# A change to a kernel

A Trainium2 kernel in Tile. Each change is traced through the code before it is run; then its result is given, and at the end why.

## The inputs

From the reference program:

~~~python
D_MODEL = 1024
BATCH = 1
SEQ = 512
DEPTH = 1
D_CONV = D_MODEL // 2
CONV_W = 3
D_RWKV = D_MODEL // 2
HEAD_SIZE = 64
N_HEADS = D_RWKV // HEAD_SIZE
DECAY_LORA = 64
ICLR_LORA = 64
GATE_LORA = 128
GN_EPS = 64e-5
D_FF = 2816
RMS_EPS = 1e-6
COLS_A = 3 * D_CONV
COLS_B = 3 * D_RWKV + DECAY_LORA + ICLR_LORA + GATE_LORA
COLS_G = 2 * D_MODEL
COLS_IN = COLS_A + COLS_B + COLS_G
SPLIT_B = [D_RWKV, 2 * D_RWKV, 3 * D_RWKV, 3 * D_RWKV + DECAY_LORA, 3 * D_RWKV + DECAY_LORA + ICLR_LORA]
_first_inputs = first_inputs
_narrow_inputs = first_inputs
DEPTH_2 = 2
GRID_W = 64
MIX_WIDTH = 2 * D_MODEL
FOURIER_WIDTH = MIX_WIDTH // 2
N_FOURIER_GROUPS = 4
FOURIER_GROUP = FOURIER_WIDTH // N_FOURIER_GROUPS
ATTN_WIDTH = MIX_WIDTH - FOURIER_WIDTH
HEAD_DIM = 128
N_Q_HEADS = ATTN_WIDTH // HEAD_DIM
N_KV_HEADS = 2
Q_PER_KV = N_Q_HEADS // N_KV_HEADS
KV_WIDTH = N_KV_HEADS * HEAD_DIM
Q_BLOCK = 128
ROPE_THETA = 10000.0
ROPE_AXIS_DIM = HEAD_DIM // 2
N_RNN_BLOCKS = 16
def setup_inputs(seed=0):
    out = dict(first_inputs(seed))
    for name, value in second_inputs(seed + 1).items():
        if name != "x":
            out[name + "_2"] = value
    return out
def setup_inputs(seed=0):
    import zlib
    import numpy as np
    out = dict(_drawn_inputs(seed))
    spreads = {}
    factors = {'even_norm_2': 8.0,
     'even_w_in_2': 5.885,
     'fourier_w_2': 5.977,
     'q_gain_2': 8.0,
     'k_gain_2': 8.0,
     'even_w_out_2': 5.898,
     'odd_norm_2': 64.0,
     'odd_w_in_2': 26.776,
     'conv_w_2': 27.6,
     'conv_b_2': 64.0,
     'gate_a_w_2': 64.0,
     'gate_a_b_2': 64.0,
     'gate_x_w_2': 60.144,
     'gate_x_b_2': 64.0,
     'rglru_lambda_2': 64.0,
     'odd_w_out_2': 26.592,
     'final_norm_2': 8.091}
    for name, (base, spread) in spreads.items():
        noise = np.random.default_rng([zlib.crc32(name.encode()), seed]).standard_normal(out[name].shape)
        drawn = base * np.exp(spread * noise) if base else spread * noise
        out[name] = __import__('jax').numpy.asarray(drawn.astype(out[name].dtype))
    for name, factor in factors.items():
        out[name] = (out[name] * factor).astype(out[name].dtype)
    return out
~~~

## The kernel

This version passes the check below. Parts that the changes do not touch are left out, as marked.

~~~python
import heapq
import numpy as np
import concourse.bass as bass
import concourse.tile as tile
from concourse import mybir
F32 = mybir.dt.float32
F32R = mybir.dt.float32r
AF = mybir.ActivationFunctionType
ALU = mybir.AluOpType
AX = mybir.AxisListType
# ... lines 11 to 21 stand in the diff
    ("ffn1_norm", 8), ("mix_norm", 8), ("ffn2_norm", 8), ("final_norm", 8),
    ("even_norm_2", 8), ("odd_norm_2", 8), ("final_norm_2", 8),
    ("mu_b", 14), ("conv_w", 12), ("w0", 4), ("a0", 4), ("k_k", 4), ("k_a", 4),
    ("r_k", 4), ("ln_x_w", 4), ("ln_x_b", 4),
    ("conv_w_2", 64), ("conv_b_2", 16), ("gate_a_b_2", 32), ("gate_x_b_2", 32),
# ... lines 27 to 33 left out
def _vec_cols(a):
    return np.ascontiguousarray(a).reshape(-1, 128).T
def _groups(w, kt, nc):
    k, n = w.shape
    return np.ascontiguousarray(
# ... lines 39 to 50 stand in the diff
    c = np.zeros((128, _NC), np.float64)
    p = np.arange(128)[:, None]
    q = np.arange(128)[None, :]
    same = (p // 64) == (q // 64)
    m = {
# ... lines 56 to 69 stand in the diff
    c[:, _COFF["reset"]:_COFF["reset"] + 512] = (np.arange(512) % 64 != 0)[None, :]
    return c.astype(np.float32)
def _rope_block():
    t = np.arange(512)
    row = (t // 64).astype(np.float32)
    col = (t % 64).astype(np.float32)
    inv = (np.float32(10000.0) ** (-np.arange(0, 64, 2, dtype=np.float32) / np.float32(64))).astype(np.float32)
    ar = (row[:, None] * inv[None]).astype(np.float32).astype(np.float64)
    ac = (col[:, None] * inv[None]).astype(np.float32).astype(np.float64)
    c = np.concatenate([np.cos(ar), np.cos(ar), np.cos(ac), np.cos(ac)], 1)
    s = np.concatenate([-np.sin(ar), np.sin(ar), -np.sin(ac), np.sin(ac)], 1)
    o = np.stack([c, s]).reshape(2, 4, 128, 128).transpose(2, 0, 1, 3)
    return np.ascontiguousarray(o).astype(np.float32)
def _dft1_block():
    c = np.arange(256)
    j = np.arange(256)
    ang = 2 * np.pi * ((c[:, None] * np.where(j < 129, j, j - 128)[None]) % 256) / 256
    t = np.where((j < 129)[None], np.cos(ang), np.sin(ang))
    return np.ascontiguousarray(t.reshape(2, 128, 256).transpose(1, 0, 2)).astype(np.float32)
def _dft2_block():
    s = np.arange(256)
    j = np.arange(256)
    sc = 1.0 / np.sqrt(512.0 * 256.0)
    out = np.zeros((2, 2, 256, 256))
# ... lines 94 to 97 left out
    out = out.reshape(2, 2, 2, 128, 256).transpose(3, 0, 1, 2, 4)
    return np.ascontiguousarray(out).astype(np.float32)
def layout(i):
    f = lambda n: np.asarray(i[n], dtype=np.float32)
    o = {}
    o["xT"] = np.ascontiguousarray(f("x")[0].T).reshape(8, 128, 512).transpose(1, 0, 2).copy()
    o["vec"] = np.ascontiguousarray(np.concatenate([_vec_cols(f(n)) for n, _ in _VECS], 1))
    o["cst"] = _const_block()
    for n in ("ffn1", "ffn2"):
        o[n + "_g"] = _groups(f(n + "_w_gate")[0], 8, 128)
        o[n + "_u"] = _groups(f(n + "_w_up")[0], 8, 128)
        wd = f(n + "_w_down")[0]
        o[n + "_d0"] = _down_groups(wd, 0, 8)
# ... lines 111 to 118 stand in the diff
    ei = f("even_w_in_2")[0]
    o["e_f"] = _groups(np.ascontiguousarray(ei[:, 0:2048]), 8, 128)
    o["e_qkv"] = _groups(np.ascontiguousarray(ei[:, 2048:3584]), 8, 256).reshape(6, 128, 2, 4, 256)
    o["e_ag"] = _groups(np.ascontiguousarray(ei[:, 3584:4608]), 8, 128)
    fw = f("fourier_w_2")[0]
    lowr = fw[:, 0:128]
    high = fw[:, [128] + list(range(255, 128, -1))]
    o["fw"] = np.ascontiguousarray(np.stack([lowr, high], 0).transpose(2, 0, 1, 3))
    qk = np.stack([f("q_gain_2")[0], f("k_gain_2")[0]], 0)
    o["qkg"] = np.ascontiguousarray(np.broadcast_to(qk[None], (128, 2, 128)))
# ... lines 129 to 135 left out
    gw = np.stack([f("gate_a_w_2")[0], f("gate_x_w_2")[0]], 0)
    gw = gw.reshape(4, 8, 2, 128, 128).transpose(1, 3, 2, 0, 4)
    o["gw"] = np.ascontiguousarray(gw)
# ... lines 139 to 142 left out
class Op:
    __slots__ = ("seq", "eng", "fn", "args", "kw", "cost", "lat", "prio", "deps", "succ", "nd",
                 "ready", "start", "end", "table", "ins", "touch", "__dict__")
def _mask(ap):
# ... lines 147 to 152 left out
    off = int(ap.offset)
# ... lines 154 to 157 left out
    for st, cnt in dims[1:]:
        if cnt == 1 or st == 0:
            continue
        if abs(st) == 1 and g > 1:
            lo = min(0, st * (cnt - 1))
            new = set()
            for q in pos:
                a = q + lo
# ... lines 166 to 168 left out
        else:
            pos = {q + st * i for q in pos for i in range(cnt)}
# ... lines 171 to 176 left out
class Rec:
# ... lines 178 to 187 left out
        self.near, self.wait = 400, 3000.0
# ... lines 189 to 191 left out
    def tile(self, ap, tag, slots, whole=False):
        self.tag[ap.tensor.name] = (tag, whole)
        self.size[tag] = slots
        return ap
    def add(self, eng, fn, args, kw, alts=()):
# ... lines 197 to 207 left out
        deps = {}
        touch = []
        for aps, wr in ((ins, False), (outs, True)):
            for ap in aps:
                nm, p0, p1, m = _mask(ap)
                if nm in self.tag and self.tag[nm][1]:
                    p0, p1, m = 0, 128, -1
# ... lines 215 to 223 left out
        o.deps = list(deps.values())
# ... lines 225 to 238 left out
    def copy(self, out, in_, engs=("scalar", "vector")):
        f = {"scalar": "copy", "vector": "tensor_copy"}
        a = [(e, f[e], (out, in_), {}) for e in engs]
        return self.add(*a[0], alts=a[1:])
    def tt(self, out, a, b, op, engs=("vector", "gpsimd")):
        l = [(e, "tensor_tensor", (out, a, b, op), {}) for e in engs]
        return self.add(*l[0], alts=l[1:])
    def schedule(self, hold=2000.0):
# ... lines 247 to 262 left out
        use = {t: np.zeros(n + 1, np.int32) for t in self.size}
        for nm, u in uses.items():
# ... lines 265 to 276 left out
        at = {e: 0.0 for e in engs}
# ... lines 278 to 289 left out
        mode, clock, win, loads = None, 0.5, 0, {}
# ... lines 291 to 316 left out
        while len(order) < n or ends:
            freed = False
            while ends and ends[0][0] <= now:
                _, _, o = heapq.heappop(ends)
# ... lines 321 to 326 left out
            while soon and soon[0][0] <= now:
                _, _, e, o = heapq.heappop(soon)
# ... lines 329 to 470 left out
        after = mybir.DependencyInfo(mybir.DependencyClass.NoSync, mybir.DependencyReason.DATA)
# ... lines 472 to 488 left out
    for st, cnt in reversed(list(ap.ap)[1:]):
# ... lines 490 to 500 left out
def _cost(o, outs, ins):
# ... lines 502 to 504 left out
    if o.eng == "tensor":
        if o.fn == "matmul":
            m = _elems(ins[0])
            k = int(ins[0].shape[0])
            up = lambda i: 32 if i <= 32 else 64 if i <= 64 else 128
# ... lines 510 to 543 left out
class Net:
    def __init__(self, tc, a, ctx, wbufs=(3, 4, 4), slots=76):
        self.tc, self.a = tc, a
        self.nc = self.rec = Rec(tc.nc)
        self.cp = ctx.enter_context(tc.tile_pool(name="cst", bufs=1))
        self.wp = ctx.enter_context(tc.tile_pool(name="wgt", bufs=1))
        self.wbufs = dict(zip(("raw", "wh", "wl"), wbufs))
        self.tp = ctx.enter_context(tc.tile_pool(name="act", bufs=1))
        self.sp = ctx.enter_context(tc.tile_pool(name="small", bufs=4))
        self.pm = ctx.enter_context(tc.tile_pool(name="pmm", bufs=8, space=PSUM))
        self.dp = ctx.enter_context(tc.tile_pool(name="dram", bufs=1, space=bass.MemoryType.DRAM))
# ... lines 555 to 559 left out
        self.cst = self.cp.tile([128, _NC], F32, name="cst")
# ... lines 561 to 563 left out
        nc.sync.dma_start(out=self.cst, in_=a["cst"])
        self.ident = self.c("ident")
        self.cr = {}
        for m in ("ones", "bones"):
            self.cr[m] = self.cp.tile([128, 128], F32R, name="r" + m)
            nc.vector.tensor_copy(self.cr[m], self.c(m))
        self.eps6 = self.cst[:, _COFF["eps"]:_COFF["eps"] + 1]
        self.epsg = self.cst[:, _COFF["eps"] + 1:_COFF["eps"] + 2]
        self.one = self.cst[:, _COFF["eps"] + 3:_COFF["eps"] + 4]
    def c(self, n, w=128):
        return self.cst[:, _COFF[n]:_COFF[n] + w]
# ... lines 575 to 577 left out
    def nm(self, p):
        self.n += 1
        return f"{p}{self.n}"
    def T(self, dt=F32, shape=(128, 512), p="t"):
        return self.rec.tile(self.tp.tile(list(shape), dt, tag="t", name=self.nm(p), bufs=self.slots),
                             "t", self.slots)
    def sm(self, n, tag=None, bufs=None):
        tag, bufs = tag or f"s{n}", bufs or 8
        return self.rec.tile(self.sp.tile([128, n], F32, tag=tag, name=self.nm("s"), bufs=bufs), tag, bufs)
    def P(self, shape=(128, 512)):
        return self.rec.tile(self.pm.tile(list(shape), F32, tag="m", name=self.nm("pm")), "m", 8, True)
    def W(self, shape=(128, 512)):
        return self.rec.tile(self.pm.tile(list(shape), F32, tag="m", name=self.nm("pw")), "m", 8, True)
    def wt(self, shape, dt, tag):
        n = self.wbufs[tag]
        return self.rec.tile(self.wp.tile(list(shape), dt, tag=tag, name=self.nm(tag), bufs=n), tag, n)
    def run(self):
# ... lines 595 to 602 stand in the diff
            o = self.nc.sync.dma_start(out=self.x[k], in_=ap[:, k])
            if after is not None:
                o.deps.append(after)
    def store_x(self):
        t = self.dp.tile([128, 8, 512], F32, name=self.nm("xd"))
# ... lines 608 to 610 left out
    def wload(self, ap, shape):
        nc = self.nc
        raw = self.wt(shape, F32, "raw")
        nc.sync.dma_start(out=raw, in_=ap)
        h = self.wt(shape, F32R, "wh")
        l = self.wt(shape, F32R, "wl")
        nc.copy(h, raw)
        nc.vector.tensor_tensor(l, raw, h.bitcast(F32), ALU.subtract)
        return h, l
    def group(self, name, g):
# ... lines 621 to 623 left out
        return self.wload(ap[g], ap.shape[1:])
    def wload_low(self, ap, low, shape):
        nc = self.nc
        raw = self.wt(shape, F32, "raw")
        nc.sync.dma_start(out=raw, in_=ap)
# ... lines 629 to 631 left out
        nc.copy(h, raw)
        return h, l
    def put_low(self, n):
        for name, g in self.later[:n]:
            ap = self.a[name]
            self.rec.bias = self.behind
            _, l = self.wload(ap[g], ap.shape[1:])
            t = self.dp.tile(list(ap.shape[1:]), F32, name=self.nm("low"))
            self.nc.sync.dma_start(out=t, in_=l.bitcast(F32))
            self.rec.bias = 0
            self.low[name, g] = t
        self.later = self.later[n:]
    def group_tm(self, g):
        return [self.wload(self.a["e_qkv"][g][:, i], (128, 4, 256)) for i in range(2)]
    def mm3(self, out, wh, wl, xh, xl, start, stop):
        nc = self.nc
        nc.tensor.matmul(out, wh, xh, start=start, stop=False)
        nc.tensor.matmul(out, wh, xl, start=False, stop=False)
        nc.tensor.matmul(out, wl, xh, start=False, stop=stop)
    def gemm(self, out, w, xs, m=0, start=True, stop=True):
        h, l = w
        n = len(xs)
        for k, (xh, xl) in enumerate(xs):
            self.mm3(out, h[:, k, m * 128:(m + 1) * 128], l[:, k, m * 128:(m + 1) * 128], xh, xl,
                     start and k == 0, stop and k == n - 1)
    def split(self, src, dt_shape=(128, 512)):
        h = self.T(F32R, dt_shape, "h")
        l = self.T(F32R, dt_shape, "l")
        self.nc.copy(h, src)
        self.nc.vector.tensor_tensor(l, src, h.bitcast(F32), ALU.subtract)
        return h, l
# ... lines 663 to 701 left out
        self.rec.bias = self.late
# ... lines 703 to 705 left out
        self.rec.bias = 0
        return xs, rstd
    def ffn(self, n):
# ... lines 709 to 711 left out
        for ch, nk in enumerate((8, 8, 6)):
            hs = []
            for gi in range(g0, g0 + nk):
                wg = self.group(n + "_g", gi)
                pg = self.P()
                self.gemm(pg, wg, xs)
# ... lines 718 to 721 left out
                nc.vector.tensor_tensor(t, pg, rstd, ALU.mult)
# ... lines 723 to 726 left out
                hs.append(self.split(u))
# ... lines 728 to 730 left out
            for m in range(8):
                wd = self.group(f"{n}_d{ch}", m)
# ... lines 733 to 736 left out
                if ch < 2:
# ... lines 738 to 755 left out
    def _mixer(self):
        nc = self.nc
        V, G, A, PE = nc.vector, nc.gpsimd, nc.scalar, nc.tensor
# ... lines 759 to 764 left out
        lo = {}
        for t in (24, 25):
            lo[t] = self._shifted(t, self._w_in(t))
        tw = lo[24]
        A.activation(tw[0:64], tw[0:64], AF.Tanh)
        self.tw = self.split(tw)
# ... lines 771 to 784 stand in the diff
            c = self.T()
            V.tensor_tensor(c, self._w_in(4 + j), self.rstd, ALU.mult)
            u = self.T()
            V.tensor_tensor(u, self._w_in(8 + j), self.rstd, ALU.mult)
            nc.tt(c, c, u, ALU.mult)
# ... lines 790 to 795 left out
            nc.tt(o, o, b, ALU.mult)
            ya.append(self.split(o))
# ... lines 798 to 823 left out
        self.pair_out(*p.pop(0))
# ... lines 825 to 827 left out
        self.pair_out(*p.pop(1))
        p[3] = pair(3)
        out_a(2)
        self.pair_out(*p.pop(2))
        out_a(3)
        gates(1, 5)
        self.pair_out(*p.pop(3))
        gates(5, 8)
        ms = []
        for h in range(4):
            w = self.group("w_out_b", h)
            for m in range(2):
# ... lines 840 to 843 left out
                G.tensor_tensor(gb[i], gb[i], ga[i], ALU.add)
                ms.append(self.split(gb[i]))
        self.load_x(xd, self.rec.ops[-1])
# ... lines 847 to 849 left out
            self.gemm(ps, w, ms)
            V.tensor_tensor(self.x[g], self.x[g], ps, ALU.add)
    def pair(self, j, rF, kF, vF):
        nc = self.nc
# ... lines 854 to 871 stand in the diff
        V.tensor_tensor_scan(cs, self.cst[:, _COFF["reset"]:_COFF["reset"] + 512], sw, 0.0, op0=ALU.mult, op1=ALU.add)
        csm = self.T()
        V.tensor_tensor(ch(csm), ch(cs), ch(cs)[:, :, 31:32].to_broadcast([128, 8, 64]), ALU.subtract)
        F = self.sm(8)
        V.tensor_copy(F[:, 7:8], csm[:, 511:512])
        V.tensor_tensor(F[:, 0:7].unsqueeze(2), ch(csm)[:, 0:7, 63:64], ch(cs)[:, 1:8, 31:32], ALU.add)
        G.tensor_tensor(sw, csm, sw, ALU.subtract)
        A.activation(sw, sw, AF.Exp, scale=KAPPA)
        eR = self.T()
        A.activation(eR, csm, AF.Exp, scale=KAPPA)
        A.activation(csm, csm, AF.Exp, scale=-KAPPA)
        eB = csm
        A.activation(F, F, AF.Exp, scale=KAPPA)
        q = self.T()
        A.activation(q, kF, AF.Square, scale=v("k_k", j))
        ss = self.P()
        self.fold(ss, "bones", q)
# ... lines 889 to 893 left out
        AR = [self.T(shape=(128, 2, 2, 128), p="ar") for _ in range(2)]
        BK = [self.T(shape=(128, 2, 2, 128), p="bk") for _ in range(2)]
        tv = lambda t, h: t[:, 256 * h:256 * h + 256].rearrange("p (a i) -> p a i", a=2)
        for h in range(2):
            V.scalar_tensor_tensor(AR[h][:, :, 0], tv(rn, h), -1.0, tv(sw, h), op0=ALU.mult, op1=ALU.mult)
            G.tensor_tensor(AR[h][:, :, 1], tv(rF, h), tv(eR, h), ALU.mult)
        V.tensor_tensor(rn, rn, ic, ALU.mult)
        for h in range(2):
            V.tensor_tensor(BK[h][:, :, 0], tv(rn, h), tv(eB, h), ALU.mult)
        V.tensor_scalar(ic, ic, v("k_a", j), self.oka[:, j:j + 1], op0=ALU.mult, op1=ALU.add)
        G.tensor_tensor(kF, kF, ic, ALU.mult)
        for h in range(2):
            G.tensor_tensor(BK[h][:, :, 1], tv(kF, h), tv(eB, h), ALU.mult)
        V.scalar_tensor_tensor(rF, rF, v("r_k", j), kF, op0=ALU.mult, op1=ALU.mult)
        pb = self.P()
# ... lines 909 to 918 stand in the diff
        ch = lambda t: t.rearrange("p (c i) -> p c i", c=8)
        BH = [self.T(p="bh"), self.T(p="kh")]
        for i in range(2):
            for h in range(2):
                G.tensor_tensor(BH[i][:, 256 * h:256 * h + 256].rearrange("p (a c i) -> p a c i", a=2, c=2),
                                BK[h][:, :, i].rearrange("p a (c i) -> p a c i", c=2),
                                F[:, 4 * h:4 * h + 4].rearrange("p (a c) -> p a c", a=2).unsqueeze(3)
                                .to_broadcast([128, 2, 2, 64]), ALU.mult)
        dF = self.T(p="dF")
        G.tensor_tensor(ch(dF), self.c("i64", 64).unsqueeze(1).to_broadcast([128, 8, 64]),
                        F.unsqueeze(2).to_broadcast([128, 8, 64]), ALU.mult)
        pv = self.W((128, 4, 128))
        for t in range(4):
# ... lines 932 to 975 stand in the diff
        V.tensor_scalar(s8, s8, 1.0 / 64, None, op0=ALU.mult)
        yc = self.T(shape=(128, 8, 64), p="yc")
        V.tensor_tensor(yc, yv, s8.unsqueeze(2).to_broadcast([128, 8, 64]), ALU.subtract)
        y2 = self.T(shape=(128, 8, 64), p="y2")
        A.activation(y2, yc, AF.Square)
        v8 = self.sm(8)
        V.tensor_reduce(v8, y2, axis=AX.X, op=ALU.add)
        V.tensor_scalar(v8, v8, 1.0 / 64, 64e-5, op0=ALU.mult, op1=ALU.add)
        r8 = self.sm(8)
        A.activation(r8, v8, AF.Sqrt)
# ... lines 986 to 991 left out
        V.tensor_tensor(yc, yc, r8.unsqueeze(2).to_broadcast([128, 8, 64]), ALU.mult)
        pt = self.W((128, 4, 128))
        yt = yc.rearrange("p (a h) i -> p a (h i)", h=2)
        for t in range(4):
            PE.transpose(pt[:, t], yt[:, t], self.ident)
        o = self.T(p="yo")
        V.tensor_scalar(o, pt.rearrange("p a i -> p (a i)"), v("ln_x_w", j), v("ln_x_b", j), op0=ALU.mult, op1=ALU.add)
        G.tensor_tensor(o, o, bon, ALU.add)
        G.tensor_tensor(o, o, gF, ALU.mult)
# ... lines 1001 to 1126 stand in the diff
        nc = self.nc
        V, G, A, PE = nc.vector, nc.gpsimd, nc.scalar, nc.tensor
        x = self.x
        g12 = self.sp.tile([128, 8], F32, tag="g12", name="g12", bufs=1)
        o1, o2 = _VOFF["final_norm"], _VOFF["even_norm_2"]
# ... lines 1132 to 1143 left out
        pt = self.W((128, 4, 128))
        for t in range(4):
            PE.transpose(pt[:, t], rstd[:, t * 128:(t + 1) * 128], self.ident)
# ... lines 1147 to 1152 left out
        d1h, d1l = self.split(d1, (128, 2, 256))
        d2h, d2l = [], []
        for tr in range(2):
            d2r = self.wt((128, 2, 2, 256), F32, "raw")
            nc.sync.dma_start(out=d2r, in_=self.a["dft2"][:, tr])
            hl = [self.split(d2r[:, e], (128, 2, 256)) for e in range(2)]
            d2h.append([h for h, _ in hl])
            d2l.append([l for _, l in hl])
        fw = []
        for gp in range(2):
            fwr = self.wt((128, 2, 2, 256), F32, "raw")
            nc.sync.dma_start(out=fwr, in_=self.a["fw"][:, :, 2 * gp:2 * gp + 2])
            gs = slice(0, 2)
            p = self.T(shape=(128, 2, 256))
            m = self.T(shape=(128, 2, 256))
            G.tensor_tensor(p, fwr[:, 0, gs], fwr[:, 1, gs], ALU.add)
            G.tensor_tensor(m, fwr[:, 1, gs], fwr[:, 0, gs], ALU.subtract)
# ... lines 1170 to 1173 left out
        for g in range(4):
            fs = []
            for m in range(2):
# ... lines 1177 to 1181 left out
                fs.append(self.split(f))
            pp = []
            for tp in range(2):
                ps = self.P((128, 2, 256))
                for tt in range(2):
                    sl = slice((2 * tp + tt) * 128, (2 * tp + tt) * 128 + 128)
# ... lines 1188 to 1207 left out
            pq = seq(c2, 1)
# ... lines 1209 to 1216 left out
            for m in range(2):
                wg = self.group("e_f", 8 + 2 * g + m)
                pg = self.P()
                self.gemm(pg, wg, xs)
                sg = self.T()
# ... lines 1222 to 1297 left out
        for tp in range(2):
# ... lines 1299 to 1301 left out
        vT = []
        for tp in range(2):
# ... lines 1304 to 1310 left out
        at = []
        for g in range(4):
            qt, cq = rot(g, qtab)
            V.tensor_scalar(cq, cq, 128.0 ** -0.5, None, op0=ALU.mult)
            for hh in range(2):
# ... lines 1316 to 1318 left out
                pa = self.P()
# ... lines 1320 to 1325 left out
                for tp in range(2):
                    pts = [self.W((128, 2, 2, 128)) for _ in range(2)]
                    for tt in range(2):
                        t = 2 * tp + tt
                        sl = slice(t * 128, t * 128 + 128)
# ... lines 1331 to 1334 left out
                        cc = cq[:, 2 * t + hh:2 * t + hh + 1]
# ... lines 1336 to 1353 left out
    def gemm_tm(self, out, w, xs, t):
        sl = slice(t * 128, t * 128 + 128)
# ... lines 1356 to 1359 left out
    def odd(self):
        nc = self.nc
        V, G, A, PE = nc.vector, nc.gpsimd, nc.scalar, nc.tensor
# ... lines 1363 to 1367 left out
        ng, ab, z, z2, sr, c8, n8, n16 = [t32(n) for n in ("ng", "ab", "z", "z2", "sr", "c8", "n8", "n16")]
        V.tensor_scalar(ng, lam, -1.0, None, op0=ALU.mult)
        V.tensor_tensor(ab, lam, ng, ALU.max)
        A.activation(ab, ab, AF.Exp, scale=-1.0)
        V.tensor_scalar(z, ab, 2.0, None, op0=ALU.add)
# ... lines 1373 to 1380 left out
        V.tensor_scalar(sr, sr, 16.0, None, op0=ALU.mult)
        V.tensor_scalar(ng, ng, 0.0, 8.0, op0=ALU.max, op1=ALU.mult)
# ... lines 1383 to 1455 left out
        def out(ys):
# ... lines 1457 to 1460 left out
            for hf in range(2):
                sl = slice(256 * hf, 256 * hf + 256)
# ... lines 1463 to 1485 left out
    def last_norm(self, hf):
        nc = self.nc
        V, G, A, PE = nc.vector, nc.gpsimd, nc.scalar, nc.tensor
# ... lines 1489 to 1500 left out
        on = self.c("ones")
# ... lines 1502 to 1563 left out
~~~

## The check

Each version is built for the chip and then run in the instruction-level simulator with its race detector on. The run must end, and the outputs must be finite and agree with the reference within bounds. A version can fail by a data race, a semaphore race, a deadlock, NaN or inf, wrong values, a read of memory that it has not written, or a refusal by the build. The simulator fills memory that was never written with NaN and refuses most reads of bytes that still belong to an earlier tile. Tile gives a tile its slot at its first write; tiles of one tag take their slots in the order in which the code first writes them, while other ready work may be reordered; a deadlock over slots is found when the kernel is built.

## Change 1, to the kernel above

~~~diff
--- before.py
+++ after.py
@@ -11,11 +11,11 @@
 PSUM = bass.MemoryType.PSUM
 S = 512
 D = 1024
-_PI = 128 * 128 + 128
-def _mats(t, tp):
-    return bass.AP(tensor=t.tensor, offset=t.offset + 4 * tp * _PI, ap=[[128, 128], [_PI, 4], [1, 128]])
+_CH = 64 * 64 + 64
+def _mats(t, c):
+    return bass.AP(tensor=t.tensor, offset=t.offset + c * _CH, ap=[[64, 64], [2 * _CH, 8], [1, 64]])
 def _diag(t, r0, nr):
-    return bass.AP(tensor=t.tensor, offset=t.offset + r0 * 128, ap=[[32 * 128 + 32, 32], [128, nr], [1, 32]])
+    return bass.AP(tensor=t.tensor, offset=t.offset + r0 * 64, ap=[[16 * 64 + 16, 64], [64, nr], [1, 16]])
 KT = 8
 KAPPA = -0.6065306597126334
 _VECS = [
@@ -39,12 +39,14 @@
         w.reshape(kt, 128, n // nc, nc).transpose(2, 1, 0, 3))
 def _down_groups(w, k0, nk, nc=128):
     return _groups(np.ascontiguousarray(w[k0 * 128:(k0 + nk) * 128]), nk, nc)
-_CST = ["ident", "ones", "bones", "mS", "mST"]
+_CST = ["ident", "ones", "bones"]
 _COFF = {n: i * 128 for i, n in enumerate(_CST)}
 _COFF["i64"] = len(_CST) * 128
 _COFF["mI"] = _COFF["i64"] + 64
-_COFF["e32"] = _COFF["mI"] + 64
-_COFF["eps"] = _COFF["e32"] + 256
+_COFF["mST"] = _COFF["mI"] + 64
+_COFF["m16"] = _COFF["mST"] + 64
+_COFF["e16"] = _COFF["m16"] + 64
+_COFF["eps"] = _COFF["e16"] + 128
 _COFF["reset"] = _COFF["eps"] + 4
 _NC = _COFF["reset"] + 512
 def _const_block():
@@ -56,14 +58,15 @@
         "ident": p == q,
         "ones": np.ones((128, 128)),
         "bones": same,
-        "mS": same & (p < q),
-        "mST": same & (q < p),
     }
     for n in _CST:
         c[:, _COFF[n]:_COFF[n] + 128] = m[n]
     c[:, _COFF["i64"]:_COFF["i64"] + 64] = (p % 64) == np.arange(64)[None, :]
     c[:, _COFF["mI"]:_COFF["mI"] + 64] = (p % 64) <= np.arange(64)[None, :]
-    c[:, _COFF["e32"]:_COFF["e32"] + 256] = np.repeat(np.eye(32).reshape(4, 256), 32, 0)
+    w = np.arange(64)[None, :]
+    c[:, _COFF["mST"]:_COFF["mST"] + 64] = w < p % 64
+    c[:, _COFF["m16"]:_COFF["m16"] + 64] = (w // 32 == p % 64 // 32) & (w % 32 < 16) & (p % 32 >= 16)
+    c[:, _COFF["e16"]:_COFF["e16"] + 128] = np.repeat(np.eye(16).reshape(2, 128), 64, 0)
     c[:, _COFF["eps"]] = 1e-6
     c[:, _COFF["eps"] + 1] = 64e-5
     c[:, _COFF["eps"] + 3] = 1.0
@@ -111,8 +114,9 @@
         o[n + "_d1"] = _down_groups(wd, 8, 8)
         o[n + "_d2"] = _down_groups(wd, 16, 6)
     o["w_in"] = _groups(f("w_in")[0], 8, 128)
-    lo = np.stack([np.concatenate([f("w_decay_up")[0], f("w_iclr_up")[0]], 0), f("w_gate_up")[0]], 1)
-    o["lora"] = np.ascontiguousarray(lo)
+    z = np.zeros((64, 512), np.float32)
+    lo = [np.concatenate([f("w_decay_up")[0], z], 0), np.concatenate([z, f("w_iclr_up")[0]], 0), f("w_gate_up")[0]]
+    o["lora"] = np.ascontiguousarray(np.stack(lo, 0))
     o["w_out_a"] = _groups(f("w_out_a")[0], 4, 256)
     o["w_out_b"] = _groups(f("w_out_b")[0], 4, 256)
     o["w_o"] = _groups(f("w_o")[0], 8, 128)
@@ -595,8 +599,7 @@
         self.rec.schedule()
         self.rec.emit(self.tc)
     def D(self, p):
-        t = self.rec.tile(self.dp.tile([8, _PI], F32, name=self.nm(p)), "dram", 99, True)
-        return t
+        return self.rec.tile(self.dp.tile([16, _CH], F32, name=self.nm(p)), "dram", 99, True)
     def load_x(self, ap, after=None):
         self.x = [self.T(p="x") for _ in range(KT)]
         for k in range(KT):
@@ -771,14 +774,18 @@
         sg = self.T()
         A.activation(sg, lo[25], AF.Sigmoid)
         self.sg = self.split(sg)
-        self.lw = self.wload(self.a["lora"], (128, 2, 512))
-        zero = self.T(shape=(128, 4, 128), p="z")
+        self.lw = []
+        for i in range(3):
+            raw = self.T()
+            nc.sync.dma_start(out=raw, in_=self.a["lora"][i])
+            self.lw.append(self.split(raw))
+        zero = self.T(shape=(128, 8, 64), p="z")
         G.memset(zero, 0.0)
         self.dab = [self.D("dab") for _ in range(2)]
         self.dtt = [self.D("dtt") for _ in range(2)]
         for i in range(2):
-            for tp in range(2):
-                nc.sync.dma_start(out=_mats(self.dtt[i], tp), in_=zero)
+            for c in range(2):
+                nc.sync.dma_start(out=_mats(self.dtt[i], c), in_=zero[64 * c:64 * c + 64])
         self.ys = []
         ya, ga, gb = [], [], []
         def conv(j):
@@ -854,18 +861,18 @@
         V, G, A, PE = nc.vector, nc.gpsimd, nc.scalar, nc.tensor
         v = self.v
         ch = lambda t: t.rearrange("p (c i) -> p c i", c=8)
-        lwh, lwl = self.lw
         cols = slice(j * 128, j * 128 + 128)
         pw = self.P()
-        self.mm3(pw, lwh[0:64, 0, cols], lwl[0:64, 0, cols], self.tw[0][0:64], self.tw[1][0:64], True, True)
+        lw = [[t[:, cols] for t in hl] for hl in self.lw]
+        self.mm3(pw, *lw[0], *self.tw, True, True)
         sw = self.T()
         A.activation(sw, pw, AF.Sigmoid, bias=v("w0", j))
         pa = self.P()
-        self.mm3(pa, lwh[64:128, 0, cols], lwl[64:128, 0, cols], self.tw[0][64:128], self.tw[1][64:128], True, True)
+        self.mm3(pa, *lw[1], *self.tw, True, True)
         ic = self.T()
         A.activation(ic, pa, AF.Sigmoid, bias=v("a0", j))
         pg = self.P()
-        self.mm3(pg, lwh[:, 1, cols], lwl[:, 1, cols], self.sg[0], self.sg[1], True, True)
+        self.mm3(pg, *lw[2], *self.sg, True, True)
         gF = self.T(p="g")
         A.copy(gF, pg)
         cs = self.T()
@@ -909,10 +916,10 @@
         self.fold(pb, "bones", rF)
         bon = self.T(p="bon")
         V.tensor_tensor(bon, vF, pb, ALU.mult)
-        ab = [self.chunk_ab(AR[tp], BK[tp]) for tp in range(2)]
-        TTs = self.inverse32(ab, j)
-        return j, AR, BK, F, vF, ab, TTs, bon, gF
-    def pair_out(self, j, AR, BK, F, vF, ab, TTs, bon, gF):
+        ab = self.chunk_ab(AR, BK)
+        TT = self.inverse16(ab, j)
+        return j, AR, BK, F, vF, ab, TT, bon, gF
+    def pair_out(self, j, AR, BK, F, vF, ab, TT, bon, gF):
         nc = self.nc
         V, G, A, PE = nc.vector, nc.gpsimd, nc.scalar, nc.tensor
         v = self.v
@@ -932,44 +939,32 @@
             PE.transpose(pv[:, t], vF[:, t * 128:(t + 1) * 128], self.ident)
         vT = self.T(shape=(128, 4, 128), p="vT")
         A.copy(vT, pv)
-        zb = [self.T(shape=(128, 4, 128), p="zb") for _ in range(2)]
-        for z in zb:
-            G.memset(z, 0.0)
-        zc = lambda c: zb[c // 4][:, c % 4]
-        st = []
-        for tp in range(2):
-            st.append(self.batch(AR[tp], BK[tp], BH, dF, vT, tp, ab[tp], TTs[tp]))
-        for tp in range(2):
-            MT, N, _, _ = st[tp]
-            for c in range(4):
-                cc = 4 * tp + c
-                if cc == 7:
-                    break
-                if cc == 0:
-                    for hh in range(2):
-                        r = slice(hh * 64, hh * 64 + 64)
-                        A.copy(zc(1)[r, r], N[r, 0])
-                    continue
-                pz = self.W((128, 64))
-                for hh in range(2):
-                    r = slice(hh * 64, hh * 64 + 64)
-                    PE.matmul(pz[r], MT[r, c], zc(cc)[r, r], start=True, stop=True)
-                for hh in range(2):
-                    r = slice(hh * 64, hh * 64 + 64)
-                    V.tensor_tensor(zc(cc + 1)[r, r], pz[r], N[r, c], ALU.add)
+        st = self.batch(AR, BK, BH, dF, vT, ab, TT)
         py = self.W((128, 4, 128))
-        for tp in range(2):
-            _, _, QG, Rh = st[tp]
-            for tt in range(2):
-                t = 2 * tp + tt
+        for t in range(4):
+            for hh in range(2):
                 for c in range(2):
                     r = slice(c * 64, c * 64 + 64)
-                    last = t == 0 and c == 0
-                    for hh in range(2):
-                        PE.matmul(py[r, t, hh * 64:hh * 64 + 64], QG[hh][r, 1, tt, 0:64],
-                                  vT[r, t, hh * 64:hh * 64 + 64], start=hh == 0, stop=last and hh == 1)
-                    if not last:
-                        PE.matmul(py[r, t], Rh[:, tt, c * 64:c * 64 + 64], zc(2 * t + c), start=False, stop=True)
+                    PE.matmul(py[r, t, hh * 64:hh * 64 + 64], st[t // 2][2][hh][r, 1, t % 2, 0:64],
+                              vT[r, t, hh * 64:hh * 64 + 64], start=t == 0 and hh == 0, stop=False)
+        zb = self.T(shape=(128, 8, 64), p="zb")
+        for cc in range(7):
+            MT, N, _, _ = st[cc // 4]
+            c = cc % 4
+            if cc == 0:
+                A.copy(zb[:, 1], N[:, 0])
+                continue
+            pz = self.W((128, 64))
+            for hh in range(2):
+                r = slice(hh * 64, hh * 64 + 64)
+                PE.matmul(pz[r], MT[r, c], zb[r, cc], start=True, stop=True)
+            V.tensor_tensor(zb[:, cc + 1], pz, N[:, c], ALU.add)
+        for cc in range(1, 8):
+            t, c = cc // 2, cc % 2
+            for hh in range(2):
+                r = slice(hh * 64, hh * 64 + 64)
+                PE.matmul(py[c * 64:c * 64 + 64, t, hh * 64:hh * 64 + 64], st[t // 2][3][r, t % 2, c * 64:c * 64 + 64],
+                          zb[r, cc], start=False, stop=True)
         yv = py.rearrange("p a (h i) -> p (a h) i", h=2)
         s8 = self.sm(8)
         V.tensor_reduce(s8, yv, axis=AX.X, op=ALU.add)
@@ -1001,126 +996,152 @@
         self.ys.append(self.split(o))
     def chunk_ab(self, AR, BK):
         V, PE = self.nc.vector, self.nc.tensor
-        X = [self.W((128, 2, 128)) for _ in range(2)]
-        for tt in range(2):
-            for hh in range(2):
-                r = slice(hh * 64, hh * 64 + 64)
-                PE.matmul(X[hh][:, tt], BK[r, tt, 0], AR[r, tt, 0], start=True, stop=True)
-        ab = self.T(shape=(128, 4, 128), p="ab")
-        b2 = lambda m: m.unsqueeze(1).to_broadcast([128, 2, 128])
-        for hh in range(2):
-            V.tensor_tensor(ab[:, 2 * hh:2 * hh + 2], X[hh], b2(self.c("mS")), ALU.mult)
+        X = self.W((128, 8, 64))
+        for tp in range(2):
+            for tt in range(2):
+                for hh in range(2):
+                    for cc in range(2):
+                        r, k = slice(hh * 64, hh * 64 + 64), slice(cc * 64, cc * 64 + 64)
+                        PE.matmul(X[k, 4 * tp + 2 * hh + tt], AR[tp][r, tt, 0, k], BK[tp][r, tt, 0, k], start=True, stop=True)
+        ab = self.T(shape=(128, 8, 64), p="ab")
+        V.tensor_tensor(ab, X, self.c("mST", 64).unsqueeze(1).to_broadcast([128, 8, 64]), ALU.mult)
         return ab
-    def inverse32(self, ab, j):
+    def inverse16(self, ab, j):
         nc = self.nc
         V = nc.vector
         dab, dtt = self.dab[j % 2], self.dtt[j % 2]
+        for c in range(2):
+            nc.sync.dma_start(out=_mats(dab, c), in_=ab[64 * c:64 * c + 64])
+        n = self.T(p="n16")[:, 0:256].rearrange("p (t k) -> p t k", t=16)
+        for g in range(2):
+            nc.sync.dma_start(out=n[64 * g:64 * g + 64], in_=_diag(dab, 0, 16))
+        V.memset(n.rearrange("p t k -> p (t k)")[:, 0:256:17], 1.0)
+        uq = self.T(p="u16")
+        U = uq[:, 0:128].rearrange("p (r t) -> p r t", r=8)
+        q = uq[:, 128:256]
+        V.tensor_copy(U, self.c("e16").rearrange("p (r t) -> p r t", r=8))
+        for t in range(1, 16):
+            p = q[:, 0:8 * t + 8].rearrange("p (r k) -> p r k", r=8)
+            V.tensor_tensor(p, U[:, :, 0:t + 1], n[:, t:t + 1, 0:t + 1].to_broadcast([128, 8, t + 1]), ALU.mult)
+            V.tensor_reduce(U[:, :, t:t + 1].rearrange("p r o -> p (r o)"), p, axis=AX.X, op=ALU.add)
+        for g in range(2):
+            nc.sync.dma_start(out=_diag(dtt, 8 * g, 8), in_=U[64 * g:64 * g + 64])
+        t = self.T(shape=(128, 8, 64), p="TT")
+        for c in range(2):
+            nc.sync.dma_start(out=t[64 * c:64 * c + 64], in_=_mats(dtt, c))
+        return t
+    def inverse64(self, ab, TT):
+        nc = self.nc
+        V, A, PE = nc.vector, nc.scalar, nc.tensor
+        f = lambda t: t.rearrange("p m i -> p (m i)")
+        a16 = self.T(shape=(128, 8, 64), p="a16")
+        nc.tt(a16, ab, self.c("m16", 64).unsqueeze(1).to_broadcast([128, 8, 64]), ALU.mult)
+        for lvl in range(2):
+            b = ab if lvl else a16
+            T = self.T(shape=(128, 8, 64), p="TN")
+            V.transpose(out=f(T), in_=f(TT))
+            p1 = self.W((128, 8, 64))
+            for m in range(8):
+                for c in range(2):
+                    k = slice(64 * c, 64 * c + 64)
+                    PE.matmul(p1[k, m], b[k, m], TT[k, m], start=True, stop=True)
+            x1 = self.T(shape=(128, 8, 64), p="XT")
+            A.copy(x1, p1)
+            p2 = self.W((128, 8, 64))
+            for m in range(8):
+                for c in range(2):
+                    k = slice(64 * c, 64 * c + 64)
+                    PE.matmul(p2[k, m], x1[k, m], T[k, m], start=True, stop=True)
+            if lvl:
+                for h in (0, 64):
+                    V.tensor_tensor(T[h + 32:h + 64, :, 0:32], T[h + 32:h + 64, :, 0:32], p2[h + 32:h + 64, :, 0:32], ALU.add)
+            else:
+                V.tensor_tensor(T, T, p2, ALU.add)
+                TT = self.T(shape=(128, 8, 64), p="TT")
+                V.transpose(out=f(TT), in_=f(T))
+        return T
+    def batch(self, AR, BK, BH, dF, vT, ab, TT):
+        nc = self.nc
+        V, G, A, PE = nc.vector, nc.gpsimd, nc.scalar, nc.tensor
+        q4 = [(hh, cc) for hh, cc in ((0, 0), (1, 1), (0, 1), (1, 0))]
+        sl = lambda i: slice(i * 64, i * 64 + 64)
+        mI = self.c("mI", 64).unsqueeze(1).to_broadcast([128, 4, 64])
+        mST = self.c("mST", 64).unsqueeze(1).to_broadcast([128, 4, 64])
+        RR = [[self.T(shape=(128, 2, 2, 128), p="R") for _ in range(2)] for _ in range(2)]
+        ak, aT = [], []
         for tp in range(2):
-            nc.sync.dma_start(out=_mats(dab, tp), in_=ab[tp])
-        N = []
-        for i in range(2):
-            n = self.T(shape=(128, 16, 32), p="n32")
-            for g in range(4):
-                nc.sync.dma_start(out=n[32 * g:32 * g + 32], in_=_diag(dab, 16 * i, 16))
-            V.memset(n.rearrange("p k t -> p (k t)")[:, 16 * i:16 * i + 33 * 15 + 1:33], 1.0)
-            N.append(n)
-        U = self.T(p="u32")[:, 0:256].rearrange("p (r t) -> p r t", r=8)
-        q = self.T(p="q32")
-        V.tensor_copy(U, self.cst[:, _COFF["e32"]:_COFF["e32"] + 256].rearrange("p (r t) -> p r t", r=8))
-        for t in range(1, 32):
-            p = q[:, 0:8 * t + 8].rearrange("p (r k) -> p r k", r=8)
-            for i in range(2):
-                k0, k1 = 16 * i, min(t + 1, 16 * i + 16)
-                if k0 < k1:
-                    V.tensor_tensor(p[:, :, k0:k1], U[:, :, k0:k1],
-                                    N[i][:, 0:k1 - k0, t:t + 1].rearrange("p k o -> p o k").to_broadcast([128, 8, k1 - k0]),
-                                    ALU.mult)
-            V.tensor_reduce(U[:, :, t:t + 1].rearrange("p r o -> p (r o)"), p, axis=AX.X, op=ALU.add)
-        for g in range(4):
-            nc.sync.dma_start(out=_diag(dtt, 8 * g, 8), in_=U[32 * g:32 * g + 32])
-        out = []
+            x = self.W((128, 2, 4, 64))
+            for tt in range(2):
+                for i in range(2):
+                    for hh, cc in q4:
+                        PE.matmul(x[sl(cc), hh, 2 * i + tt], BK[tp][sl(hh), tt, i, sl(cc)], AR[tp][sl(hh), tt, 1, sl(cc)],
+                                  start=True, stop=True)
+            y = self.W((128, 4, 64))
+            for tt in range(2):
+                for hh, cc in q4:
+                    PE.matmul(y[sl(cc), 2 * hh + tt], AR[tp][sl(hh), tt, 0, sl(cc)], BK[tp][sl(hh), tt, 1, sl(cc)],
+                              start=True, stop=True)
+            for hh in range(2):
+                V.tensor_tensor(RR[tp][hh].rearrange("p i t s -> p (i t) s")[:, :, 0:64], x[:, hh], mI, ALU.mult)
+            t = self.T(p="ak")[:, 0:256].rearrange("p (q s) -> p q s", q=4)
+            V.tensor_tensor(t, y, mST, ALU.mult)
+            ak.append(t)
         for tp in range(2):
-            t = self.T(shape=(128, 4, 128), p="TT")
-            nc.sync.dma_start(out=t, in_=_mats(dtt, tp))
-            out.append(t)
-        return out
-    def batch(self, AR, BK, BH, dF, vT, tp, ab, TT):
-        nc = self.nc
-        V, G, A, PE = nc.vector, nc.gpsimd, nc.scalar, nc.tensor
-        c = self.c
-        b4 = lambda m: m.unsqueeze(1).to_broadcast([128, 4, 128])
-        b2 = lambda m: m.unsqueeze(1).to_broadcast([128, 2, 128])
-        ak = self.T(shape=(128, 4, 128), p="ak")
-        RR = [self.T(shape=(128, 2, 2, 128), p="R") for _ in range(2)]
-        mI = c("mI", 64).unsqueeze(1).to_broadcast([128, 4, 64])
-        for hh in range(2):
-            px = self.W((128, 512))
-            x = px[:, 0:256].rearrange("p (i t s) -> p i t s", i=2, t=2)
-            y = px[:, 256:512].rearrange("p (t s) -> p t s", t=2)
-            r = slice(hh * 64, hh * 64 + 64)
+            pa = self.W((128, 2, 128))
+            pb = self.W((128, 2, 2, 128))
             for tt in range(2):
-                for cc in range(2):
-                    k = slice(cc * 64, cc * 64 + 64)
-                    for i in range(2):
-                        PE.matmul(x[k, i, tt], BK[r, tt, i, k], AR[r, tt, 1, k], start=True, stop=True)
-                PE.matmul(y[:, tt], AR[r, tt, 0], BK[r, tt, 1], start=True, stop=True)
-            V.tensor_tensor(RR[hh].rearrange("p i t s -> p (i t) s")[:, :, 0:64],
-                            x.rearrange("p i t s -> p (i t) s"), mI, ALU.mult)
-            V.tensor_tensor(ak[:, 2 * hh:2 * hh + 2], y, b2(c("mST")), ALU.mult)
-        pa = self.W((128, 2, 128))
-        pb = self.W((128, 2, 2, 128))
-        for tt in range(2):
-            t = 2 * tp + tt
-            PE.transpose(pa[:, tt], AR[:, tt, 0], self.ident)
-            for i in range(2):
-                PE.transpose(pb[:, i, tt], BH[i][:, t * 128:(t + 1) * 128], self.ident)
-        aTRh = self.T(shape=(128, 2, 2, 128), p="aT")
-        aT, Rh = aTRh[:, 0], aTRh[:, 1]
-        A.copy(aT, pa)
-        for hh in range(2):
-            A.copy(RR[hh][:, :, :, 64:128], pb[:, :, :, hh * 64:hh * 64 + 64])
-        T = self.T(shape=(128, 4, 128), p="TN")
-        V.transpose(out=T.rearrange("p a i -> p (a i)"), in_=TT.rearrange("p a i -> p (a i)"))
-        p1 = self.W((128, 4, 32))
-        p2 = self.W((128, 4, 32))
-        x1 = self.T(p="XT")[:, 0:128].rearrange("p (q i) -> p q i", q=4)
-        for b in (0, 64):
-            lo, up = slice(b, b + 32), slice(b + 32, b + 64)
-            for q in range(4):
-                PE.matmul(p1[up, q], ab[lo, q, up], T[lo, q, lo], start=True, stop=True)
-            A.copy(x1[up], p1[up])
-        for b in (0, 64):
-            lo, up = slice(b, b + 32), slice(b + 32, b + 64)
-            for q in range(4):
-                PE.matmul(p2[up, q], TT[up, q, up], x1[up, q], start=True, stop=True)
-            V.tensor_tensor(T[up, :, lo], T[up, :, lo], p2[up], ALU.add)
-        for hh in range(2):
-            pd = self.W((128, 2, 128))
-            for tt in range(2):
-                PE.matmul(pd[:, tt], T[:, 2 * hh + tt], RR[hh][:, 0, tt], start=True, stop=True)
-            A.copy(RR[hh][:, 0], pd)
-        for hh in range(2):
-            pq = self.W((128, 2, 128))
-            for tt in range(2):
-                PE.matmul(pq[:, tt], ak[:, 2 * hh + tt], RR[hh][:, 0, tt], start=True, stop=True)
-            V.tensor_tensor(RR[hh][:, 1], RR[hh][:, 1], pq, ALU.add)
-        MN = self.T(shape=(128, 2, 4, 64), p="MN")
-        MT, N = MN[:, 0], MN[:, 1]
+                t = 2 * tp + tt
+                PE.transpose(pa[:, tt], AR[tp][:, tt, 0], self.ident)
+                for i in range(2):
+                    PE.transpose(pb[:, i, tt], BH[i][:, t * 128:(t + 1) * 128], self.ident)
+            t = self.T(shape=(128, 2, 2, 128), p="aT")
+            A.copy(t[:, 0], pa)
+            aT.append(t)
+            for hh in range(2):
+                A.copy(RR[tp][hh][:, :, :, 64:128], pb[:, :, :, hh * 64:hh * 64 + 64])
+        T = self.inverse64(ab, TT)
+        for tp in range(2):
+            pd = self.W((128, 4, 128))
+            for hh in range(2):
+                for tt in range(2):
+                    q = 2 * hh + tt
+                    for cc in range(2):
+                        PE.matmul(pd[sl(cc), q], T[sl(cc), 4 * tp + q], RR[tp][hh][sl(cc), 0, tt], start=True, stop=True)
+            for hh in range(2):
+                A.copy(RR[tp][hh][:, 0], pd[:, 2 * hh:2 * hh + 2])
+        for tp in range(2):
+            pq = self.W((128, 4, 128))
+            for hh in range(2):
+                for tt in range(2):
+                    q = 2 * hh + tt
+                    for cc in range(2):
+                        PE.matmul(pq[sl(cc), q], ak[tp][sl(cc), q], RR[tp][hh][sl(cc), 0, tt], start=True, stop=True)
+            for hh in range(2):
+                V.tensor_tensor(RR[tp][hh][:, 1], RR[tp][hh][:, 1], pq[:, 2 * hh:2 * hh + 2], ALU.add)
         ch = lambda t: t.rearrange("p t (c i) -> p c t i", c=2)
         cc4 = lambda t: t.rearrange("p (t c) i -> p c t i", c=2)
         dv = dF.rearrange("p (t c i) -> p c t i", t=4, c=2)
-        for cc in range(2):
-            k = slice(cc * 64, cc * 64 + 64)
-            pm = self.W((128, 2, 192))
-            for hh in range(2):
-                r = slice(hh * 64, hh * 64 + 64)
-                for tt in range(2):
-                    PE.matmul(pm[r, tt, 0:128], aT[k, tt, r], RR[hh][k, 0, tt], start=True, stop=True)
-                    PE.matmul(pm[r, tt, 128:192], RR[hh][k, 1, tt, 64:128], vT[k, 2 * tp + tt, r], start=True, stop=True)
-            V.tensor_tensor(ch(Rh)[:, cc], pm[:, :, 0:64], ch(AR[:, :, 1])[:, cc], ALU.add)
-            V.tensor_tensor(cc4(MT)[:, cc], pm[:, :, 64:128], dv[:, cc, 2 * tp:2 * tp + 2], ALU.add)
-            A.copy(cc4(N)[:, cc], pm[:, :, 128:192])
-        return MT, N, RR, Rh
+        out = []
+        for tp in range(2):
+            MN = self.T(shape=(128, 2, 4, 64), p="MN")
+            MT, N = MN[:, 0], MN[:, 1]
+            pm = [self.W((128, 2, 192)) for _ in range(2)]
+            for tt in range(2):
+                for hh, cc in q4:
+                    R = RR[tp][hh]
+                    PE.matmul(pm[cc][sl(hh), tt, 0:128], aT[tp][sl(cc), 0, tt, sl(hh)], R[sl(cc), 0, tt], start=True, stop=True)
+                for hh, cc in q4:
+                    R = RR[tp][hh]
+                    PE.matmul(pm[cc][sl(hh), tt, 128:192], R[sl(cc), 1, tt, 64:128], vT[sl(cc), 2 * tp + tt, sl(hh)],
+                              start=True, stop=True)
+            Rh = aT[tp][:, 1]
+            for cc in range(2):
+                V.tensor_tensor(cc4(MT)[:, cc], pm[cc][:, :, 64:128], dv[:, cc, 2 * tp:2 * tp + 2], ALU.add)
+                A.copy(cc4(N)[:, cc], pm[cc][:, :, 128:192])
+            for cc in range(2):
+                V.tensor_tensor(ch(Rh)[:, cc], pm[cc][:, :, 0:64], ch(AR[tp][:, :, 1])[:, cc], ALU.add)
+            out.append((MT, N, RR[tp], Rh))
+        return out
     def even(self):
         self._even()
     def _even(self):
~~~

### Trace

1. Hunks in order.
- `_CH`, `_mats`, `_diag`: DRAM patterns become 64×64 matrices, 16×16 diagonal blocks on 64 partitions.
- `_CST`, `_COFF`, `_const_block`: `mS` removed; `mST`, `m16` are 64 columns, `e16` 128.
- `layout`: `lora` becomes three [128,512] blocks, two zero-padded.
- `D`: DRAM tile [16,`_CH`].
- `_mixer`: `lw` through tag "t" and `split`; `zero` [128,8,64] fills `dtt`.
- `pair`: K=128 LoRA `mm3`; one `chunk_ab`; `inverse16`.
- `pair_out`: `py` in one bank, reordered; one `zb`, no memset.
- `chunk_ab`, `inverse16`, `inverse64`, `batch`: 64×64 matmuls into shared PSUM tiles of tag "m".

2. DRAM indices. `_CH`=4160. `_mats(t,c)` puts matrix m at (2m+c)·4160, at most 15·4160; rows step 64 and end at 4095. `_diag` steps 1040 per partition, and 4·1040=4160, so partition p is block p%4 of matrix p//4. p=63, `nr`=16: 65520+960+15=66495 < 66560. Block b starts at 16b·64+16b, and b=3 ends at 3120+975=4095, so the 64-element pad is never read. `dab` is fully written before `_diag`. Off-diagonal `dtt` bytes come from `zero`. Closed.

3. `inverse16`. `n[p,t,k]`=ab[t,k], strictly lower by `mST` (w < p%64), and the stride-17 memset sets the diagonal to 1. `e16` gives partitions 0–63 rows 0–7 and partitions 64–127 rows 8–15, matching `_diag(dtt, 8*g, 8)`. t=1 writes `q[0:16]`; t=15 writes `q[0:128]`, inside `uq[:,128:256]`. U[r,t]=δ+Σ_{k<t}U[r,k]·L[t,k], so U=T16ᵀ with T=(I−L)⁻¹. All reads are of written columns.

4. `inverse64`. Level 0: `V.transpose` works on 32×32 blocks; TT is 16-block diagonal, so T=T16. p1=a16ᵀ·TT=(T·A)ᵀ, p2=x1ᵀ·T=T·A·T, and T+p2 is T32. `m16` keeps row%32≥16, column%32<16 in the same 32-block. Level 1: the lower-left block of T32·L·T32 is T22·L21·T11, added at `[h+32:h+64,:,0:32]`. `batch` uses T as lhsT, so Tᵀ·R; the old code built the same orientation (p2=TTᵀ·abᵀ·T with upper `ab`). Values agree.

5. LoRA. `self.tw` is split over all 128 partitions of `lo[24]`; the zero halves cancel the other 64 rows, all finite. f32r operands come from `split`. Three raw tiles and six halves join tag "t" (76 slots); the peak cannot be formed from the printed lines.

6. `zb` without memset. Slot 1 is written by `A.copy`, slots 2–7 by the add at cc=1..6. Reads: `zb[r,cc]` for cc=1..6 in the chain, 1..7 in the last loop. Slot 0 is never read. `pz` is written on both halves before the add. Closed.

7. Written-bits of `py`. `start=t == 0 and hh == 0` holds for c=0 and c=1, which clear the bank on quadrants 0–1 and 2–3. The other 14 writes find clear bits on disjoint columns and overwrite. The second loop adds once onto set bits for cc=1..7. The Trainium skill, "PSUM — Partial Sum Buffer", gives this idiom as valid. The order of the start matmul against the rest depends on `Rec`; `W` marks the tile whole, and the rest of `add` is left out. The old `py` already used `stop=True` per region with `start=False`, but there after a `start=True` in that same region. By the written bits alone, values hold.

8. Row tiles against banks. The Trainium skill, "TensorE: Matmul & The Clock Gate", states that the row tile follows the start partition of `lhsT`/`rhs`, the column tile follows the output partition, and matmuls in distinct row groups run concurrently. The PSUM page of the Trainium skill states that two TensorE writes from different row tiles of one tiling mode into one bank × quadrant raise a collision, and that software must synchronise them; different quadrants are independent. Tile gives two TensorE instructions queue order only. In the passing code, `X[hh]`, `px` per hh and `pm` per cc gave each row tile its own tile, and where a tile was shared (`pz`, first `py` matmul, `p1`, `p2`) row tile and output partitions moved together; the `Rh` matmul into `py` used all 128 rows.

9. `chunk_ab` by hand: `PE.matmul(X[k, 4*tp+2*hh+tt], AR[tp][r,...], BK[tp][r,...])`, with row tile r=hh and output partitions k=cc. X is 8·64·4=2048 B, one bank.
- tp=0, tt=0, hh=0, cc=0: rows 0–63, quadrants 0–1, slot 0.
- hh=0, cc=1: rows 0–63, quadrants 2–3, slot 0.
- hh=1, cc=0: rows 64–127, quadrants 0–1, slot 2.
- hh=1, cc=1: rows 64–127, quadrants 2–3, slot 2.
- tt=1, hh=0, cc=0: rows 0–63, quadrants 0–1, slot 1.
- last trip tp=1, tt=1, hh=1: slot 7, again the other row tile than slot 5.

Does anything separate matmul 1 from matmul 3? They are different row tiles in the same bank and quadrants, with disjoint columns. Matmul 2 lies between, in the same row tile as 1 and another column tile; in-order completion does not stop the tiles from overlapping. No printed line places a semaphore or a read of X between them; the only reader is the `tensor_tensor` after all 16. The whole-tile flag feeds the dependency list of `Rec`, and the printed edge class in its emit code is `NoSync`, an ordering edge. Its use is left out. The printed lines show an unsynchronised cross-row-tile write to one bank and quadrant, on every call of `pair`.

10. `batch`, same test. `x` is one bank: `q4` issues (hh,cc)=(0,0),(1,1),(0,1),(1,0). Quadrants 0–1 get row tile 0 from (0,0) and row tile 1 from (1,0), which is directly followed by (0,0) of the next i. Same conflict, now between adjacent matmuls; `y` repeats it. `pd`, `pq`, `p1`, `p2`, `pz`: row tile equals output half, clean. `pm[cc]`: row tile cc has its own tile of 1536 B, clean.

11. Last `py` loop: operands at rows r=hh, output at partitions c. For one cc, hh=0 and hh=1 are adjacent, in different row tiles, on the same quadrants of `py`. Both need only `zb[:,cc]`, one write, so no wait falls between them. A third instance.

12. Legality and space. VectorE instructions read at most one PSUM tensor; `A.copy` and `V` readers of one `pm[cc]` are serialised by Tile. `nc.tt(a16,…)` is SBUF only, so GpSimd is allowed. In `batch` the PSUM tiles are released after their readers, and no stage holds 8 at once by need: `py` is allocated after `batch` returns. The constant block shrinks from 1540 to 1284 columns.

13. Weighing. Indices, arithmetic, written-bits and first reads close. Slot pressure on tag "t" is possible but unproven. The row-tile conflict stands in the issue order itself, first in `chunk_ab` at j=0, then in `x`, `y` and the last `py` loop. The forecast is a PSUM bank conflict reported as a race. A pass needs the left-out lines to synchronise those matmuls, and a refusal at build is the lesser alternative.

Verdict before the run: it fails with a data race (chance of passing: 22 in 100).

### Result

The version failed with a data race.

~~~text
PsumBankConflict: PSUM bank conflict (core 0): PE WRITE(pw718_795) and the earlier PE WRITE(pw718_795) both use PSUM bank 4, partitions 0-31, and nothing orders them: the earlier instruction is PE instruction #1867 and engine PE is only synchronized with PE instructions through #1840. PSUM collision: two Tensor Engine matmuls from different row tiles (stationary operands at SBUF partitions 0 and 64, tiling mode 64x64) write the same PSUM bank quadrant (partitions 0-63 and 0-63) without ordering. The PE array runs different row tiles of one tiling mode concurrently; on trn2 this is NRT error 1004 (PSUM_COLLISION) at 4 or more fp32 columns per matmul and silently wrong sums at 1-2 columns.
Prior Instruction I-5991 :  PE Matmult wait:S[DVE_49]>=328 out=[dt.float32@pw718_795_set:[[512, 64], [1, 64]]] in=[dt.float32@bk712_789_set:[[512, 64], [1, 64]], dt.float32@ar710_787_set:[[512, 64], [1, 64]]] start_tensor_calc=True stop_tensor_calc=True tile_size=(64, 64) tile_position=(0, 0) 
Current Instruction I-5993 :  PE Matmult out=[dt.float32@pw718_795_set+128:[[512, 64], [1, 64]]] in=[dt.float32@bk712_789_set+32768:[[512, 64], [1, 64]], dt.float32@ar710_787_set+32768:[[512, 64], [1, 64]]] start_tensor_calc=True stop_tensor_calc=True tile_size=(64, 64) tile_position=(64, 0) 
~~~

## Trying a fix

Step 9 found it: `pw718_795` is `X` of `chunk_ab`. I-5991 is its matmul 1 at slot 0; I-5993 is matmul 3, whose output offset +128 is slot 2. Their row tiles start at partitions 0 and 64. Steps 10 and 11 name the repeats in `x`, `y` and `py`.

~~~diff
--- before.py
+++ after.py
@@ -947,5 +947,7 @@
                     r = slice(c * 64, c * 64 + 64)
                     PE.matmul(py[r, t, hh * 64:hh * 64 + 64], st[t // 2][2][hh][r, 1, t % 2, 0:64],
-                              vT[r, t, hh * 64:hh * 64 + 64], start=t == 0 and hh == 0, stop=False)
+                              vT[r, t, hh * 64:hh * 64 + 64], start=True, stop=True)
+        yl = self.T(shape=(128, 4, 128), p="yl")
+        A.copy(yl, py)
         zb = self.T(shape=(128, 8, 64), p="zb")
         for cc in range(7):
@@ -960,11 +962,16 @@
                 PE.matmul(pz[r], MT[r, c], zb[r, cc], start=True, stop=True)
             V.tensor_tensor(zb[:, cc + 1], pz, N[:, c], ALU.add)
+        yr = [self.W((128, 4, 64)) for _ in range(2)]
         for cc in range(1, 8):
             t, c = cc // 2, cc % 2
             for hh in range(2):
                 r = slice(hh * 64, hh * 64 + 64)
-                PE.matmul(py[c * 64:c * 64 + 64, t, hh * 64:hh * 64 + 64], st[t // 2][3][r, t % 2, c * 64:c * 64 + 64],
-                          zb[r, cc], start=False, stop=True)
-        yv = py.rearrange("p a (h i) -> p (a h) i", h=2)
+                PE.matmul(yr[hh][c * 64:c * 64 + 64, t], st[t // 2][3][r, t % 2, c * 64:c * 64 + 64],
+                          zb[r, cc], start=True, stop=True)
+        for hh in range(2):
+            for c in range(2):
+                k, i = slice(c * 64, c * 64 + 64), slice(hh * 64, hh * 64 + 64)
+                V.tensor_tensor(yl[k, 1 - c:4, i], yl[k, 1 - c:4, i], yr[hh][k, 1 - c:4], ALU.add)
+        yv = yl.rearrange("p a (h i) -> p (a h) i", h=2)
         s8 = self.sm(8)
         V.tensor_reduce(s8, yv, axis=AX.X, op=ALU.add)
@@ -997,5 +1004,5 @@
     def chunk_ab(self, AR, BK):
         V, PE = self.nc.vector, self.nc.tensor
-        X = self.W((128, 8, 64))
+        X = [self.W((128, 4, 64)) for _ in range(2)]
         for tp in range(2):
             for tt in range(2):
@@ -1003,7 +1010,11 @@
                     for cc in range(2):
                         r, k = slice(hh * 64, hh * 64 + 64), slice(cc * 64, cc * 64 + 64)
-                        PE.matmul(X[k, 4 * tp + 2 * hh + tt], AR[tp][r, tt, 0, k], BK[tp][r, tt, 0, k], start=True, stop=True)
+                        PE.matmul(X[hh][k, 2 * tp + tt], AR[tp][r, tt, 0, k], BK[tp][r, tt, 0, k], start=True, stop=True)
         ab = self.T(shape=(128, 8, 64), p="ab")
-        V.tensor_tensor(ab, X, self.c("mST", 64).unsqueeze(1).to_broadcast([128, 8, 64]), ALU.mult)
+        for tp in range(2):
+            for hh in range(2):
+                m = 4 * tp + 2 * hh
+                V.tensor_tensor(ab[:, m:m + 2], X[hh][:, 2 * tp:2 * tp + 2],
+                                self.c("mST", 64).unsqueeze(1).to_broadcast([128, 2, 64]), ALU.mult)
         return ab
     def inverse16(self, ab, j):
@@ -1067,23 +1078,23 @@
         sl = lambda i: slice(i * 64, i * 64 + 64)
         mI = self.c("mI", 64).unsqueeze(1).to_broadcast([128, 4, 64])
-        mST = self.c("mST", 64).unsqueeze(1).to_broadcast([128, 4, 64])
+        mST = self.c("mST", 64).unsqueeze(1).to_broadcast([128, 2, 64])
         RR = [[self.T(shape=(128, 2, 2, 128), p="R") for _ in range(2)] for _ in range(2)]
         ak, aT = [], []
         for tp in range(2):
-            x = self.W((128, 2, 4, 64))
+            x = [self.W((128, 6, 64)) for _ in range(2)]
             for tt in range(2):
                 for i in range(2):
                     for hh, cc in q4:
-                        PE.matmul(x[sl(cc), hh, 2 * i + tt], BK[tp][sl(hh), tt, i, sl(cc)], AR[tp][sl(hh), tt, 1, sl(cc)],
+                        PE.matmul(x[hh][sl(cc), 2 * i + tt], BK[tp][sl(hh), tt, i, sl(cc)], AR[tp][sl(hh), tt, 1, sl(cc)],
                                   start=True, stop=True)
-            y = self.W((128, 4, 64))
             for tt in range(2):
                 for hh, cc in q4:
-                    PE.matmul(y[sl(cc), 2 * hh + tt], AR[tp][sl(hh), tt, 0, sl(cc)], BK[tp][sl(hh), tt, 1, sl(cc)],
+                    PE.matmul(x[hh][sl(cc), 4 + tt], AR[tp][sl(hh), tt, 0, sl(cc)], BK[tp][sl(hh), tt, 1, sl(cc)],
                               start=True, stop=True)
             for hh in range(2):
-                V.tensor_tensor(RR[tp][hh].rearrange("p i t s -> p (i t) s")[:, :, 0:64], x[:, hh], mI, ALU.mult)
+                V.tensor_tensor(RR[tp][hh].rearrange("p i t s -> p (i t) s")[:, :, 0:64], x[hh][:, 0:4], mI, ALU.mult)
             t = self.T(p="ak")[:, 0:256].rearrange("p (q s) -> p q s", q=4)
-            V.tensor_tensor(t, y, mST, ALU.mult)
+            for hh in range(2):
+                V.tensor_tensor(t[:, 2 * hh:2 * hh + 2], x[hh][:, 4:6], mST, ALU.mult)
             ak.append(t)
         for tp in range(2):
~~~

Each bank × quadrant now receives one row tile between reads: `X`, `x` and `yr` have a tile per `hh`, and `py` keeps row tile and output half equal. The adds skip the one unwritten slot of `yr`. `X` and `yr` each take one more of the 8 PSUM slots than before, and `yl` one of the 76, written after the last reads of `vT`. Slots, and the DMA and inverse paths, which no completed run has covered, are what can still fail. Chance of passing: 77 in 100.

The patched version passed the check.

The patch cures the fault: in `X`, `x` and `yr` each row tile has its own PSUM tile, and `py` pairs row tile with output half. The pass confirms the whole on the simulator (not run on a chip); the hunks for `x`, `y` and `py` were not tested alone. Given up are the single bank for `py` and the sum formed inside it: `yl` takes a copy and four adds, `ab` four products in place of one, and each `ak` tile two in place of one.

## Why change 1 failed

The rule comes from the Trainium skill, "PSUM — Partial Sum Buffer": different row tiles of one tiling mode must not write one bank and quadrant at once, and software must separate them. Before the change these lines were protected by one tile per row tile, `X[hh]`.

The fault is real on a chip: at 64 columns per matmul the run would end with error 1004 where the writes overlap (not run).

The trace in hindsight. Step 9 decided it. Two phrases are false. Step 1 lists `inverse16` among the functions with matmuls into PSUM tiles; it holds only DMAs and VectorE instructions, which changes nothing in the finding. Step 11: "Both need only `zb[:,cc]`"; both also read `st[t // 2][3]` (`Rh`), written for both halves by one `tensor_tensor` per `cc`, so the finding stands. Step 9 rested on left-out lines of `Rec`; the result settles that no wait separates the pair. Step 5 left the peak of tag "t" open; the build succeeded. Step 7's order of the start matmuls also rested on left-out lines and was not tested, as the patched version gives every `py` matmul `start=True` and accumulates nothing there. The trace did not test the first `py` loop against the last, where row tiles also differ; in the patched version the last loop writes `yr` instead.

To carry over. When a change merges small matmuls into one PSUM tile, list for each matmul the operands' start partition (row tile) and the output quadrants. Two different row tiles of one tiling mode on one bank and quadrant need separate tiles, or a wait or an explicit drain between them, even with disjoint columns.
